# A change to a kernel

A Trainium2 kernel in Tile. Each change is traced through the code before it is run; then its result is given, and at the end why.

## The inputs

From the reference program:

~~~python
D_MODEL = 1024
BATCH = 1
SEQ = 512
DEPTH = 1
MEM_LEN = 256
CHUNK = 128
A_GROUPS = 8
A_WIDTH = D_MODEL
A_GROUP_DIM = A_WIDTH // A_GROUPS
SB_HEADS = 8
SB_HEAD_DIM = D_MODEL // SB_HEADS
SB_WIDTH = SB_HEADS * SB_HEAD_DIM
Q_BLOCK = 128
MEM_HEADS = 4
MEM_HEAD_DIM = 128
MEM_WIDTH = MEM_HEADS * MEM_HEAD_DIM
N_EXPERTS = 64
TOP_K = 8
N_GROUPS = 8
TOPK_GROUPS = 4
EXPERT_HIDDEN = 256
SHARED_HIDDEN = 256
ROUTED_SCALE = 2.5
MOE_BLOCK = 256
LN_EPS = 1e-5
ALPHA = (2 * DEPTH) ** 0.25
BETA = (8 * DEPTH) ** -0.25
IN_WIDTH = 2 * A_WIDTH + 3 * SB_WIDTH + 2 * D_MODEL
kernel_name = "hybrid_gmlp_stickbreak_mem_moe_deepnorm"
_drawn_inputs = setup_inputs
def setup_inputs(seed: int = 0) -> dict:
    key = jax.random.key(seed)
    ks = jax.random.split(key, 32)
    f32 = jnp.float32
    def nrm(k, shape, scale):
        return jax.random.normal(k, shape, f32) * scale
    return {
        "x": nrm(ks[0], (BATCH, SEQ, D_MODEL), 1.0),
        "mem": nrm(ks[1], (BATCH, MEM_LEN, D_MODEL), 1.0),
        "ln_in_g": 1.0 + nrm(ks[2], (D_MODEL,), 0.02),
        "ln_in_b": nrm(ks[3], (D_MODEL,), 0.02),
        "w_in": nrm(ks[4], (DEPTH, D_MODEL, IN_WIDTH), D_MODEL ** -0.5),
        "b_in": nrm(ks[5], (DEPTH, IN_WIDTH), 0.02),
        "ln_v_g": 1.0 + nrm(ks[6], (DEPTH, A_WIDTH), 0.02),
        "ln_v_b": nrm(ks[7], (DEPTH, A_WIDTH), 0.02),
        "w_spatial": nrm(ks[8], (DEPTH, A_GROUPS, CHUNK, CHUNK), CHUNK ** -0.5),
        "b_spatial": 1.0 + nrm(ks[9], (DEPTH, A_GROUPS, CHUNK), 0.02),
        "w_out": nrm(ks[10], (DEPTH, D_MODEL, D_MODEL), BETA * D_MODEL ** -0.5),
        "ln1_g": 1.0 + nrm(ks[11], (DEPTH, D_MODEL), 0.02),
        "ln1_b": nrm(ks[12], (DEPTH, D_MODEL), 0.02),
        "w_mem_q": nrm(ks[13], (DEPTH, D_MODEL, MEM_WIDTH), D_MODEL ** -0.5),
        "w_mem_kv": nrm(ks[14], (DEPTH, D_MODEL, 2 * MEM_WIDTH), D_MODEL ** -0.5),
        "w_mem_o": nrm(ks[15], (DEPTH, MEM_WIDTH, D_MODEL), BETA * MEM_WIDTH ** -0.5),
        "ln2_g": 1.0 + nrm(ks[16], (DEPTH, D_MODEL), 0.02),
        "ln2_b": nrm(ks[17], (DEPTH, D_MODEL), 0.02),
        "w_router": nrm(ks[18], (DEPTH, D_MODEL, N_EXPERTS), D_MODEL ** -0.5),
        "router_bias": nrm(ks[19], (DEPTH, N_EXPERTS), 0.01),
        "w_exp_gate": nrm(ks[20], (DEPTH, N_EXPERTS, D_MODEL, EXPERT_HIDDEN), D_MODEL ** -0.5),
        "w_exp_up": nrm(ks[21], (DEPTH, N_EXPERTS, D_MODEL, EXPERT_HIDDEN), D_MODEL ** -0.5),
        "w_exp_down": nrm(ks[22], (DEPTH, N_EXPERTS, EXPERT_HIDDEN, D_MODEL), BETA * EXPERT_HIDDEN ** -0.5),
        "w_sh_gate": nrm(ks[23], (DEPTH, D_MODEL, SHARED_HIDDEN), D_MODEL ** -0.5),
        "w_sh_up": nrm(ks[24], (DEPTH, D_MODEL, SHARED_HIDDEN), D_MODEL ** -0.5),
        "w_sh_down": nrm(ks[25], (DEPTH, SHARED_HIDDEN, D_MODEL), BETA * SHARED_HIDDEN ** -0.5),
        "ln3_g": 1.0 + nrm(ks[26], (DEPTH, D_MODEL), 0.02),
        "ln3_b": nrm(ks[27], (DEPTH, D_MODEL), 0.02),
    }
def setup_inputs(seed=0):
    import zlib
    import numpy as np
    out = dict(_drawn_inputs(seed))
    spreads = {}
    factors = {'ln_v_g': 3.783, 'ln_v_b': 4.184, 'b_spatial': 4.178, 'ln3_g': 2.801, 'ln3_b': 3.118}
    for name, (base, spread) in spreads.items():
        noise = np.random.default_rng([zlib.crc32(name.encode()), seed]).standard_normal(out[name].shape)
        drawn = base * np.exp(spread * noise) if base else spread * noise
        out[name] = __import__('jax').numpy.asarray(drawn.astype(out[name].dtype))
    for name, factor in factors.items():
        out[name] = (out[name] * factor).astype(out[name].dtype)
    return out
~~~

## The kernel

This version passes the check below.

~~~python
from contextlib import ExitStack
from itertools import chain
import concourse.bass as bass
import concourse.tile as tile
from concourse import mybir
from concourse.masks import make_identity
from concourse._compat import with_exitstack
FT = mybir.dt.float32
FR = mybir.dt.float32r
BF = mybir.dt.bfloat16
I32 = mybir.dt.int32
AF = mybir.ActivationFunctionType
OP = mybir.AluOpType
PSUM = bass.MemoryType.PSUM
DRAM = bass.MemoryType.DRAM
T = 512
D = 1024
KC = 8
NCH = 4
H = 8
MH = 4
ML = 256
NE = 64
EH = 256
ALPHA = 2.0 ** 0.25
EPS = 1e-5
SCALE = 128.0 ** -0.5
NEG = -1e30
def _pairs(first, last, part):
    out, e, owed = [], first, 0.0
    while e < last - 1:
        if owed >= 1.0:
            out.append(e)
            owed -= 2.0 * (1.0 - part)
            e += 2
        else:
            owed += part
            e += 1
    return out
RA, RP = 3, 7
PAIRS = _pairs(4, 62, 0.55)
@with_exitstack
def decoder_layer(ctx: ExitStack, tc: tile.TileContext, I, out, dbg=None):
    nc = tc.nc
    dbg = dbg or {}
    cp = ctx.enter_context(tc.tile_pool(name="cp", bufs=1, reuse_waits="tile"))
    wq = ctx.enter_context(tc.tile_pool(name="wq", bufs=4, reuse_waits="tile"))
    pp = ctx.enter_context(tc.tile_pool(name="pp", bufs=1, space=PSUM))
    dp = ctx.enter_context(tc.tile_pool(name="dp", bufs=1, space=DRAM))
    sm = ctx.enter_context(tc.tile_pool(name="sm", bufs=4, reuse_waits="tile"))
    wr = ctx.enter_context(tc.tile_pool(name="wr", bufs=1, reuse_waits="tile"))
    ring = Ring(wr, 4)
    xx = ctx.enter_context(tc.tile_pool(name="xx", bufs=1, reuse_waits="tile"))
    xp_ctx = ctx.enter_context(ExitStack())
    xp = xp_ctx.enter_context(tc.tile_pool(name="xp", bufs=1, reuse_waits="tile"))
    x2d = dp.tile([T, D], FT, name="x2d")
    accs = [dp.tile([T, D], FT, name="acc%d" % i) for i in range(2)]
    x2dv = x2d.rearrange("(c t) d -> t c d", t=128)
    accv = [a.rearrange("(c t) d -> t c d", t=128) for a in accs]
    def accps(i=None):
        return pp.tile([128, 512], FT, name="acc", tag="a", bufs=4)
    def trps():
        return pp.tile([128, 512], FT, name="trp", tag="b", bufs=2)
    def zps():
        return pp.tile([128, 512], FT, name="zp", tag="c", bufs=2)
    idf = cp.tile([128, 128], FT, name="idf")
    make_identity(nc, idf)
    mhalf = cp.tile([128, 1], FT, name="mhalf")
    nc.vector.memset(mhalf, -0.5)
    def bcast(src, n):
        return bass.AP(tensor=src.tensor, offset=src.offset, ap=[[0, 128], [1, n]])
    def split(hi, lo, src):
        return nc.scalar.copy(hi, src), nc.vector.tensor_sub(lo, src, hi.bitcast(FT))
    def mm3(ps, s, m, start, stop):
        nc.tensor.matmul(ps, s[0], m[0], start=start, stop=False)
        nc.tensor.matmul(ps, s[0], m[1], start=False, stop=False)
        nc.tensor.matmul(ps, s[1], m[0], start=False, stop=stop)
    def wpieces(view, K, N):
        per = min(K, 2048 // N)
        kk = max(1, 1024 // N)
        raw = []
        for k0 in range(0, K, per):
            raw.append(ring.tile([128, per, N]))
            nc.sync.dma_start(raw[-1], view[:, k0:k0 + per])
        for k0, r in zip(range(0, K, per), raw):
            for k1 in range(0, per, kk):
                hi = wq.tile([128, kk, N], FR, name="whi", tag="h")
                lo = wq.tile([128, kk, N], FR, name="wlo", tag="l")
                split(hi, lo, r[:, k1:k1 + kk])
                for j in range(kk):
                    yield k0 + k1 + j, (hi[:, j], lo[:, j])
    def resident(view, K, N):
        return [w for _, w in wpieces(view, K, N)]
    def ln_load(g, b):
        gt = xx.tile([128, D], FT, name="lng", tag="t0")
        bt = xx.tile([128, D], FT, name="lnb", tag="t1")
        nc.sync.dma_start(gt, bcast(g, D))
        nc.sync.dma_start(bt, bcast(b, D))
        return gt, bt
    def layer_norm(dst, src, gb):
        st = sm.tile([128, 2, 6], FT, name="st", tag="st")
        for j in range(2):
            nc.vector.bn_stats(st[:, j], src[:, j * 512:(j + 1) * 512])
        mv = sm.tile([128, 2], FT, name="mv", tag="mv")
        nc.vector.bn_aggr(mv, st)
        rs = sm.tile([128, 1], FT, name="rs", tag="rs")
        nc.vector.tensor_scalar(rs, mv[:, 1:2], EPS, None, op0=OP.add)
        nc.gpsimd.tensor_tensor(rs, rs, mhalf, op=OP.pow)
        nc.vector.scalar_tensor_tensor(dst, src, mv[:, 0:1], gb[0], op0=OP.subtract, op1=OP.mult)
        nc.vector.scalar_tensor_tensor(dst, dst, rs, gb[1], op0=OP.mult, op1=OP.add)
    xTh = xp.tile([128, KC, T], FR, name="xTh", tag="xTh")
    xTl = xp.tile([128, KC, T], FR, name="xTl", tag="xTl")
    X = [xx.tile([128, D], FT, name="X%d" % c, tag="x%d" % c) for c in range(NCH)]
    def residual(c, n0, ps, sums):
        sl = X[c][:, n0:n0 + 512]
        nc.vector.scalar_tensor_tensor(sl, sl, ALPHA, ps, op0=OP.mult, op1=OP.add,
                                       accum_out=sums[:, c, n0 // 512:n0 // 512 + 1])
    def norm_in(c, gb, junk):
        nm = sm.tile([128, 1], FT, name="nm", tag="nm")
        nc.scalar.activation(junk, X[c], AF.Identity, accum_out=nm)
        nc.vector.tensor_scalar(nm, nm, -1.0 / D, None, op0=OP.mult)
        norm_tail(c, nm, gb, junk)
    def residual_norm(c, sums, gb, junk):
        nm = sm.tile([128, 1], FT, name="nm", tag="nm")
        nc.vector.tensor_scalar(nm, sums[:, c, 0:1], sums[:, c, 1:2], -1.0 / D, op0=OP.add, op1=OP.mult)
        return norm_tail(c, nm, gb, junk)
    def norm_tail(c, nm, gb, junk):
        sq = sm.tile([128, 1], FT, name="sq", tag="sq")
        nc.scalar.activation(junk, X[c], AF.Square, bias=nm, accum_out=sq)
        nc.vector.tensor_scalar(sq, sq, 1.0 / D, EPS, op0=OP.mult, op1=OP.add)
        nc.gpsimd.tensor_tensor(sq, sq, mhalf, op=OP.pow)
        nc.vector.scalar_tensor_tensor(X[c], X[c], nm, gb[0], op0=OP.add, op1=OP.mult)
        return nc.vector.scalar_tensor_tensor(X[c], X[c], sq, gb[1], op0=OP.mult, op1=OP.add)
    def xs(k, c):
        return xTh[:, k, c * 128:(c + 1) * 128], xTl[:, k, c * 128:(c + 1) * 128]
    def xm(k):
        return xTh[:, k], xTl[:, k]
    def transpose_split(hi, lo, src, c):
        sv = src.rearrange("t (p k) -> t k p", k=KC)
        for k0 in range(0, KC, 4):
            ps = trps().rearrange("p (k t) -> p k t", k=4)
            for k in range(4):
                nc.tensor.transpose(ps[:, k], sv[:, k0 + k], idf)
            sl = (slice(None), slice(k0, k0 + 4), slice(c * 128, (c + 1) * 128))
            last = split(hi[sl], lo[sl], ps)
        return last
    Kf = xx.tile([128, MH, ML], FT, name="Kf", tag="t2")
    Vf = xx.tile([128, 2, 512], FT, name="Vf", tag="t3")
    xv = I["x"][0].rearrange("(c t) d -> t c d", t=128)
    with tc.tile_pool(name="pk", bufs=1, reuse_waits="tile") as pk:
        mth = pk.tile([128, KC, ML], FR, name="mth")
        mtl = pk.tile([128, KC, ML], FR, name="mtl")
        mts = []
        w_kv = I["w_mem_kv"][0].rearrange("(p k) n -> p k n", k=KC)
        for c in range(2):
            mt = pk.tile([128, D], FT, name="mt", tag="mt", bufs=2)
            nc.sync.dma_start(mt, I["mem"][0, c * 128:(c + 1) * 128])
            mts.append(mt)
        for c in range(2):
            on_act, on_dve = transpose_split(mth, mtl, mts[c], c)
        wk = wpieces(w_kv[:, :, 0:512], KC, 512)
        with tc.issue_after(on_act.ins), tc.issue_after(on_dve.ins):
            w0 = next(wk)
        for c in range(NCH):
            nc.sync.dma_start(X[c], xv[:, c])
        gb = ln_load(I["ln_in_g"], I["ln_in_b"])
        junk = pk.tile([128, D], FT, name="junk")
        brow = pk.tile([56, 128], FT, name="brow")
        acc = [accps() for _ in range(MH)]
        for k, w in chain([w0], wk):
            if k == 4:
                nc.sync.dma_start(brow, I["b_in"][0].rearrange("(j p) -> j p", p=128))
            for j in range(MH):
                js = slice(j * 128, (j + 1) * 128)
                mm3(acc[j][:, 0:ML], (w[0][:, js], w[1][:, js]), (mth[:, k], mtl[:, k]), k == 0, k == KC - 1)
        for j in range(MH):
            nc.scalar.copy(Kf[:, j], acc[j][:, 0:ML])
        bps = zps()
        nc.tensor.transpose(bps[:, 0:56], brow, idf[0:56, 0:56])
        bcol = cp.tile([128, 56], FT, name="bcol")
        nc.vector.tensor_copy(bcol, bps[:, 0:56])
        for c in range(NCH):
            norm_in(c, gb, junk)
            transpose_split(xTh, xTl, X[c], c)
        acc = [accps() for _ in range(2)]
        for k, w in wpieces(w_kv[:, :, 512:1024], KC, 512):
            for c in range(2):
                cs = slice(c * 128, (c + 1) * 128)
                mm3(acc[c], (mth[:, k, cs], mtl[:, k, cs]), w, k == 0, k == KC - 1)
        for c in range(2):
            nc.scalar.copy(Vf[:, c], acc[c])
    w_in = I["w_in"][0].rearrange("(p k) n -> p k n", k=KC)
    def proj_tok(view, N, evac):
        acc = [accps() for _ in range(NCH)]
        for k, w in wpieces(view, KC, N):
            for c in range(NCH):
                mm3(acc[c][:, 0:N], xs(k, c), w, k == 0, k == KC - 1)
        for c in range(NCH):
            evac(c, acc[c][:, 0:N])
    def proj_feat(view, N, evac):
        nb = N // 128
        acc = [accps() for _ in range(nb)]
        for k, w in wpieces(view, KC, N):
            for j in range(nb):
                s = (w[0][:, j * 128:(j + 1) * 128], w[1][:, j * 128:(j + 1) * 128])
                mm3(acc[j], s, xm(k), k == 0, k == KC - 1)
        for j in range(nb):
            evac(j, acc[j])
    nmask = cp.tile([128, 128], FT, name="nmask")
    nc.vector.memset(nmask, 0.0)
    nc.gpsimd.affine_select(nmask, nmask, pattern=[[-1, 128]], base=0, channel_multiplier=1,
                            compare_op=OP.is_gt, fill=NEG)
    ones = cp.tile([128, 1], FT, name="ones")
    nc.vector.memset(ones, 1.0)
    yp_ctx = ctx.enter_context(ExitStack())
    yq = yp_ctx.enter_context(tc.tile_pool(name="yq", bufs=1, reuse_waits="tile"))
    Y = [yq.tile([128, T], FT, name="Y%d" % h, tag="y%d" % h) for h in range(H)]
    with tc.tile_pool(name="pb", bufs=1, reuse_waits="tile") as pb:
        ATh = pb.tile([128, NCH, T], FR, name="ATh")
        ATl = pb.tile([128, NCH, T], FR, name="ATl")
        nc.vector.memset(ATh[:, 3, 256:384].bitcast(FT), 0.0)
        nc.vector.memset(ATl[:, 3, 256:384].bitcast(FT), 0.0)
        def fm_split(tag, base, dst):
            def evac(j, ps):
                hi = pb.tile([128, T], FR, name=tag + "h", tag=tag + "h", bufs=2)
                lo = pb.tile([128, T], FR, name=tag + "l", tag=tag + "l", bufs=2)
                b = bcol[:, base + j:base + j + 1]
                nc.scalar.activation(hi, ps, AF.Identity, bias=b)
                nc.vector.scalar_tensor_tensor(lo, ps, b, hi.bitcast(FT), op0=OP.add, op1=OP.subtract)
                dst.append((hi, lo))
            return evac
        def attend(h, q, k, v):
            for i in range(NCH):
                n = 128 * (i + 1)
                nn = max(n, 256)
                tq = slice(i * 128, n)
                zp = zps()
                mm3(zp[:, 0:nn], (q[0][:, tq], q[1][:, tq]), (k[0][:, 0:nn], k[1][:, 0:nn]), True, True)
                nc.vector.tensor_tensor(zp[:, tq], zp[:, tq], nmask, op=OP.add)
                be = pb.tile([128, T], FT, name="be", tag="be", bufs=2)
                sy = pb.tile([128, T + 1], FT, name="sy", tag="sy", bufs=1)
                qq = pb.tile([128, T], FT, name="qq", tag="qq", bufs=1)
                nc.scalar.activation(be[:, 0:n], zp[:, 0:n], AF.Sigmoid, scale=SCALE)
                nc.scalar.activation(sy[:, 0:n], zp[:, 0:n], AF.Sigmoid, scale=-SCALE)
                nc.vector.memset(sy[:, n:n + 1], 1.0)
                nc.vector.tensor_tensor_scan(qq[:, 0:n][:, ::-1], sy[:, 1:n + 1][:, ::-1], ones.to_broadcast([128, n]),
                                             1.0, op0=OP.mult, op1=OP.mult)
                nc.vector.tensor_tensor(be[:, 0:n], be[:, 0:n], qq[:, 0:n], op=OP.mult)
                ps = trps().rearrange("p (j t) -> p j t", j=4)
                for j in range(i + 1):
                    nc.tensor.transpose(ps[:, j], be[:, j * 128:(j + 1) * 128], idf)
                split(ATh[:, 0:i + 1, tq], ATl[:, 0:i + 1, tq], ps[:, 0:i + 1])
            yp = zps()
            for j in range(NCH):
                t0 = min(128 * j, 256)
                mm3(yp[:, t0:T], (v[0][:, j], v[1][:, j]), (ATh[:, j, t0:T], ATl[:, j, t0:T]),
                    j == 0, j == NCH - 1)
            nc.vector.tensor_tensor(Y[h], Y[h], yp, op=OP.mult)
        for hp in range(H // 2):
            c0 = hp * 256
            qs, ks = [], []
            proj_feat(w_in[:, :, 2 * D + c0:2 * D + c0 + 256], 256, fm_split("q", 16 + 2 * hp, qs))
            proj_feat(w_in[:, :, 3 * D + c0:3 * D + c0 + 256], 256, fm_split("k", 24 + 2 * hp, ks))
            vh = pb.tile([128, NCH, 256], FR, name="vh", tag="vh")
            vl = pb.tile([128, NCH, 256], FR, name="vl", tag="vl")
            bvb = pb.tile([128, 256], FT, name="bvb", tag="bvb", bufs=2)
            nc.scalar.dma_start(bvb, bcast(I["b_in"][0, 4 * D + c0:4 * D + c0 + 256], 256))
            def v_evac(c, ps):
                nc.vector.tensor_tensor(ps, ps, bvb, op=OP.add)
                split(vh[:, c], vl[:, c], ps)
            proj_tok(w_in[:, :, 4 * D + c0:4 * D + c0 + 256], 256, v_evac)
            def gate_evac(j, ps):
                h = 2 * hp + j
                nc.scalar.activation(Y[h], ps, AF.Sigmoid, bias=bcol[:, 48 + h:49 + h])
            proj_feat(w_in[:, :, 6 * D + c0:6 * D + c0 + 256], 256, gate_evac)
            for j in range(2):
                dl = slice(j * 128, (j + 1) * 128)
                attend(2 * hp + j, qs[j], ks[j], (vh[:, :, dl], vl[:, :, dl]))
    up_ctx = ctx.enter_context(ExitStack())
    up = up_ctx.enter_context(tc.tile_pool(name="up", bufs=1, reuse_waits="tile"))
    U = [up.tile([128, T], FT, name="U%d" % h, tag="u%d" % h) for h in range(H)]
    with tc.tile_pool(name="pa", bufs=1, reuse_waits="tile") as pa:
        V = pa.tile([128, NCH, D], FT, name="V")
        bva = pa.tile([128, D], FT, name="bva")
        nc.scalar.dma_start(bva, bcast(I["b_in"][0, D:2 * D], D))
        bsp = pa.tile([128, H, 128], FT, name="bsp")
        nc.scalar.dma_start(bsp.rearrange("p g t -> p (g t)"), bcast(I["b_spatial"][0], D))
        wsp = pa.tile([128, H, 128], FT, name="wsp")
        nc.scalar.dma_start(wsp, I["w_spatial"][0].rearrange("g t s -> t g s"))
        gbv = ln_load(I["ln_v_g"], I["ln_v_b"])
        def v_block(n0):
            def evac(c, ps):
                sl = V[:, c, n0:n0 + 512]
                nc.vector.tensor_tensor(sl, ps, bva[:, n0:n0 + 512], op=OP.add)
                nc.scalar.activation(sl, sl, AF.Gelu)
            proj_tok(w_in[:, :, D + n0:D + n0 + 512], 512, evac)
        def u_block(n0):
            def evac(j, ps):
                h = n0 // 128 + j
                nc.scalar.activation(U[h], ps, AF.Gelu, bias=bcol[:, h:h + 1])
            proj_feat(w_in[:, :, n0:n0 + 512], 512, evac)
        v_block(0)
        v_block(512)
        wT = pa.tile([128, H, 128], FT, name="wT")
        for g in range(H):
            nc.gpsimd.affine_select(wsp[:, g], wsp[:, g], pattern=[[-1, 128]], base=0,
                                    channel_multiplier=1, compare_op=OP.is_ge, fill=0.0)
        for g0 in range(0, H, 4):
            ps = trps().rearrange("p (k t) -> p k t", k=4)
            for g in range(4):
                nc.tensor.transpose(ps[:, g], wsp[:, g0 + g], idf)
            nc.vector.tensor_copy(wT[:, g0:g0 + 4], ps)
        for c in range(NCH):
            layer_norm(V[:, c], V[:, c], gbv)
        u_block(0)
        u_block(512)
        for g in range(H):
            ps = zps().rearrange("p (c t) -> p c t", c=NCH)
            for c in range(NCH):
                nc.tensor.matmul(ps[:, c], V[:, c, g * 128:(g + 1) * 128], wT[:, g],
                                 start=True, stop=True)
            tm = pa.tile([128, NCH, 128], FT, name="tm", tag="tm", bufs=2)
            nc.vector.tensor_tensor(tm, ps, bsp[:, g][:, None, :].to_broadcast([128, NCH, 128]), op=OP.add)
            uv = U[g].rearrange("p (c t) -> p c t", c=NCH)
            nc.vector.tensor_tensor(uv, uv, tm, op=OP.mult)
    w2x = ctx.enter_context(tc.tile_pool(name="w2x", bufs=1, side="right", reuse_waits="tile"))
    kv_ctx = ctx.enter_context(ExitStack())
    kvp = kv_ctx.enter_context(tc.tile_pool(name="kvp", bufs=1, side="right", reuse_waits="tile"))
    KTh = kvp.tile([128, MH, ML], FR, name="KTh")
    KTl = kvp.tile([128, MH, ML], FR, name="KTl")
    Vl = kvp.tile([128, 2, 512], FR, name="Vl")
    with tc.tile_pool(name="pm", bufs=1, reuse_waits="tile") as pm:
        gb1 = ln_load(I["ln1_g"], I["ln1_b"])
        M = []
        def ga_block(n0):
            def evac(j, ps):
                h = n0 // 128 + j
                sg = pm.tile([128, T], FT, name="sg", tag="sg", bufs=2)
                nc.scalar.activation(sg, ps, AF.Sigmoid, bias=bcol[:, 40 + h:41 + h])
                nc.vector.tensor_tensor(sg, sg, U[h], op=OP.mult)
                nc.vector.tensor_tensor(sg, sg, Y[h], op=OP.add)
                M.append((up.tile([128, T], FR, name="Mh%d" % h, tag="u%d" % h),
                          yq.tile([128, T], FR, name="Ml%d" % h, tag="y%d" % h)))
                split(*M[h], sg)
                if "mT" in dbg:
                    nc.sync.dma_start(dbg["mT"][h * 128:(h + 1) * 128], sg)
            proj_feat(w_in[:, :, 5 * D + n0:5 * D + n0 + 512], 512, evac)
        ga_block(0)
        ga_block(512)
        split(KTh, KTl, Kf)
        Vh = xx.tile([128, 2, 512], FR, name="Vh", tag="t2")
        split(Vh, Vl, Vf)
        w_out = I["w_out"][0].rearrange("(k p) n -> p k n", p=128)
        sums = pm.tile([128, NCH, 2], FT, name="sums")
        junk = pm.tile([128, D], BF, name="junk")
        acc = [accps() for _ in range(NCH)]
        for k, w in wpieces(w_out[:, :, 0:512], KC, 512):
            for c in range(NCH):
                cs = slice(c * 128, (c + 1) * 128)
                mm3(acc[c], (M[k][0][:, cs], M[k][1][:, cs]), w, k == 0, k == KC - 1)
        for c in range(NCH):
            residual(c, 0, acc[c], sums)
        wo = resident(w_out[:, :, 512:1024], KC, 512)
        for c in range(NCH):
            cs = slice(c * 128, (c + 1) * 128)
            ps = accps()
            for k in range(KC):
                mm3(ps, (M[k][0][:, cs], M[k][1][:, cs]), wo[k], k == 0, k == KC - 1)
            residual(c, 512, ps, sums)
            residual_norm(c, sums, gb1, junk)
            transpose_split(xTh, xTl, X[c], c)
    up_ctx.close()
    yp_ctx.close()
    if "x1" in dbg:
        [nc.sync.dma_start(dbg["x1"][c * 128:(c + 1) * 128], X[c]) for c in range(NCH)]
    ring.add(w2x, 2)
    rp_ctx = ctx.enter_context(ExitStack())
    rt = rp_ctx.enter_context(tc.tile_pool(name="rt", bufs=1, reuse_waits="tile"))
    iota1 = cp.tile([128, 128], FT, name="iota1")
    nc.gpsimd.iota(iota1, pattern=[[1, 128]], base=1, channel_multiplier=0,
                   allow_small_or_imprecise_dtypes=True)
    posm = cp.tile([128, NCH, NE], FT, name="posm")
    PL = 5
    pay = cp.tile([128, NCH, NE, PL], BF, name="pay")
    cnt = cp.tile([128, NE], FT, name="cnt")
    wroh = rt.tile([128, KC, NE], FR, name="wroh")
    wrol = rt.tile([128, KC, NE], FR, name="wrol")
    rb = rt.tile([128, NE], FT, name="rb")
    nc.scalar.dma_start(rb, bcast(I["router_bias"], NE))
    before = rt.tile([128, 128], BF, name="before")
    nc.vector.memset(before, 1.0)
    nc.gpsimd.affine_select(before, before, pattern=[[1, 128]], base=0, channel_multiplier=-1,
                            compare_op=OP.is_gt, fill=0.0)
    onesb = rt.tile([128, 128], BF, name="onesb")
    nc.vector.memset(onesb, 1.0)
    nc.gpsimd.iota(pay[:, :, :, 0], pattern=[[0, NCH], [0, NE]], base=0, channel_multiplier=1,
                   allow_small_or_imprecise_dtypes=True)
    nc.gpsimd.iota(pay[:, :, :, 1], pattern=[[128, NCH], [0, NE]], base=-1024, channel_multiplier=0,
                   allow_small_or_imprecise_dtypes=True)
    Mb = rt.tile([128, NCH, NE], BF, name="Mb")
    W = rt.tile([128, NCH, NE], FT, name="W")
    G12 = rt.tile([128, NCH, 12], FT, name="G12")
    nc.vector.memset(G12, NEG)
    g8 = rt.tile([128, NCH, 8], FT, name="g8")
    def route(c0):
        cc = slice(c0, c0 + 2)
        ts = slice(c0 * 128, c0 * 128 + 256)
        lT = zps()[0:NE, 0:256]
        for k in range(KC):
            mm3(lT, (wroh[:, k], wrol[:, k]), (xTh[:, k, ts], xTl[:, k, ts]), k == 0, k == KC - 1)
        lTs = rt.tile([NE, 256], FT, name="lTs")
        nc.scalar.copy(lTs, lT)
        lg = zps()[:, 0:2 * NE].rearrange("p (c e) -> p c e", c=2)
        for i in range(2):
            nc.tensor.transpose(lg[:, i], lTs[:, i * 128:(i + 1) * 128], idf[0:NE, 0:NE])
        sc = rt.tile([128, 2, NE], FT, name="sc")
        nc.scalar.activation(sc, lg, AF.Sigmoid)
        se = rt.tile([128, 2, NE], FT, name="se")
        nc.vector.tensor_tensor(se, sc, rb[:, None, :].to_broadcast([128, 2, NE]), op=OP.add)
        m8 = rt.tile([128, 2, 8, 8], FT, name="m8")
        for i in range(2):
            for g in range(8):
                nc.vector.max(m8[:, i, g], se[:, i, g * 8:(g + 1) * 8])
        nc.vector.tensor_tensor(G12[:, cc, 0:8], m8[:, :, :, 0], m8[:, :, :, 1], op=OP.add)
        for i in range(2):
            nc.vector.max(g8[:, c0 + i], G12[:, c0 + i, 0:8])
        nc.vector.memset(g8[:, cc, 4:8], NEG)
        gr = rt.tile([128, 2, 12], FT, name="gr")
        for i in range(2):
            nc.vector.match_replace(gr[:, i], g8[:, c0 + i], G12[:, c0 + i], -NEG)
        gk = rt.tile([128, 2, 8], FT, name="gk")
        nc.vector.tensor_scalar(gk, gr[:, :, 0:8], -NEG, NEG, op0=OP.is_lt, op1=OP.mult)
        sev = se.rearrange("p c (g e) -> p (c g) e", g=8)
        gkv = gk.rearrange("p c g -> p (c g)")
        nc.vector.tensor_tensor(sev, sev, gkv[:, :, None].to_broadcast([128, 16, 8]), op=OP.add)
        t8 = rt.tile([128, 2, 8], FT, name="t8")
        su = rt.tile([128, 2], FT, name="su2")
        for i in range(2):
            nc.vector.max(t8[:, i], se[:, i])
            nc.vector.match_replace(se[:, i], t8[:, i], se[:, i], -NEG)
        nc.vector.tensor_scalar(Mb[:, cc], se, -NEG, None, op0=OP.is_ge)
        for i in range(2):
            nc.vector.scalar_tensor_tensor(W[:, c0 + i], se[:, i], -NEG, sc[:, i], op0=OP.is_ge, op1=OP.mult,
                                           accum_out=su[:, i:i + 1])
        nc.vector.reciprocal(su, su)
        nc.vector.scalar_tensor_tensor(W[:, cc], W[:, cc], 2.5, su[:, :, None].to_broadcast([128, 2, NE]),
                                       op0=OP.mult, op1=OP.mult)
        nc.vector.tensor_copy(pay[:, cc, :, 2], W[:, cc])
        nc.vector.tensor_tensor(W[:, cc], W[:, cc], pay[:, cc, :, 2], op=OP.subtract)
        nc.vector.tensor_copy(pay[:, cc, :, 3], W[:, cc])
        nc.vector.tensor_tensor(pay[:, cc, :, 4], W[:, cc], pay[:, cc, :, 3], op=OP.subtract)
    with tc.tile_pool(name="pc", bufs=1, reuse_waits="tile") as pc:
        gb2 = ln_load(I["ln2_g"], I["ln2_b"])
        wro = pc.tile([128, KC, NE], FT, name="wro")
        nc.scalar.dma_start(wro, I["w_router"][0].rearrange("(p k) n -> p k n", k=KC))
        split(wroh, wrol, wro)
        sums = pc.tile([128, NCH, 2], FT, name="sums")
        junk = pc.tile([128, D], BF, name="junk")
        QTh = pc.tile([128, MH, T], FR, name="QTh")
        QTl = pc.tile([128, MH, T], FR, name="QTl")
        wqm = resident(I["w_mem_q"][0].rearrange("(p k) n -> p k n", k=KC), KC, 512)
        def mem_q(hf, j):
            hs = slice(hf * 256, (hf + 1) * 256)
            js = slice(j * 128, (j + 1) * 128)
            ps = accps()[:, 0:256]
            for k in range(KC):
                mm3(ps, (wqm[k][0][:, js], wqm[k][1][:, js]), (xTh[:, k, hs], xTl[:, k, hs]),
                    k == 0, k == KC - 1)
            nc.scalar.activation(QTh[:, j, hs], ps, AF.Copy, scale=-SCALE)
            nc.vector.scalar_tensor_tensor(QTl[:, j, hs], ps, -SCALE, QTh[:, j, hs].bitcast(FT),
                                           op0=OP.mult, op1=OP.subtract)
        def softmax(hf, h):
            exs = []
            for c in range(2):
                cs = slice(hf * 256 + c * 128, hf * 256 + (c + 1) * 128)
                zp = zps()
                mm3(zp[:, 0:ML], (QTh[:, h, cs], QTl[:, h, cs]), (KTh[:, h], KTl[:, h]), True, True)
                mx = sm.tile([128, 1], FT, name="mx", tag="mx")
                nc.vector.tensor_reduce(out=mx, in_=zp[:, 0:ML], op=OP.min, axis=mybir.AxisListType.X)
                ex = pc.tile([128, ML], FT, name="ex", tag="ex", bufs=3)
                su = sm.tile([128, 1], FT, name="su", tag="su")
                nc.scalar.activation(ex, zp[:, 0:ML], AF.Exp, scale=-1.0, bias=mx, accum_out=su)
                nc.vector.reciprocal(su, su)
                nc.vector.tensor_scalar(ex, ex, su, None, op0=OP.mult)
                exs.append(ex)
            return exs
        def weights_T(exs):
            PTh = pc.tile([128, 2, 256], FR, name="PTh", tag="PTh", bufs=2)
            PTl = pc.tile([128, 2, 256], FR, name="PTl", tag="PTl", bufs=2)
            ps = trps().rearrange("p (j t) -> p j t", j=2)
            for c in range(2):
                for j in range(2):
                    nc.tensor.transpose(ps[:, j, c * 128:(c + 1) * 128], exs[c][:, j * 128:(j + 1) * 128], idf)
            split(PTh, PTl, ps)
            return PTh, PTl
        def values(hf, h, P):
            hs = slice(hf * 256, (hf + 1) * 256)
            op = accps()[:, 0:256]
            ds_ = slice(h * 128, (h + 1) * 128)
            for j in range(2):
                mm3(op, (Vh[:, j, ds_], Vl[:, j, ds_]), (P[0][:, j], P[1][:, j]), j == 0, j == 1)
            split(QTh[:, h, hs], QTl[:, h, hs], op)
        def mem_o(c, n0):
            cs = slice(c * 128, (c + 1) * 128)
            ps = accps()
            for k in range(MH):
                w = (wo[k][0][:, n0:n0 + 512], wo[k][1][:, n0:n0 + 512])
                mm3(ps, (QTh[:, k, cs], QTl[:, k, cs]), w, k == 0, k == MH - 1)
            residual(c, n0, ps, sums)
        def norm(c):
            last = residual_norm(c, sums, gb2, junk)
            nc.scalar.dma_start(x2dv[:, c], X[c])
            return last
        def finish(c):
            transpose_split(xTh, xTl, X[c], c)
            ax = pc.tile([128, D], FT, name="ax", tag="ax", bufs=1)
            nc.scalar.activation(ax, X[c], AF.Copy, scale=ALPHA)
            nc.scalar.dma_start(accv[0][:, c], ax)
        for j in range(MH - 1):
            mem_q(0, j)
        fill = [lambda j=j: mem_q(1, j) for j in range(MH)]
        wo = []
        def load_wo():
            wo.extend(resident(I["w_mem_o"][0].rearrange("(k p) n -> p k n", p=128), MH, D))
        fill2 = [lambda: mem_o(0, 0), lambda: (mem_o(0, 512), norm(0)),
                 lambda: mem_o(1, 0), lambda: (mem_o(1, 512), norm(1))]
        fill += fill2
        heads = [(hf, h) for hf in range(2) for h in range(MH)]
        z = softmax(*heads[0])
        mem_q(0, MH - 1)
        for i, (hf, h) in enumerate(heads):
            P = weights_T(z)
            if i + 1 < len(heads):
                z = softmax(*heads[i + 1])
            fill[i]()
            values(hf, h, P)
            if i == MH - 1:
                load_wo()
        finish(0)
        mem_o(2, 0)
        mem_o(2, 512)
        norm(2)
        finish(1)
        mem_o(3, 0)
        mem_o(3, 512)
        last = norm(3)
        with tc.issue_after(last.ins):
            route(0)
        finish(2)
        finish(3)
        route(2)
    if "x2" in dbg:
        [nc.sync.dma_start(dbg["x2"][c * 128:(c + 1) * 128], X[c]) for c in range(NCH)]
    if "W" in dbg:
        nc.sync.dma_start(dbg["W"].rearrange("(c t) e -> t c e", t=128), W)
    pps = zps()
    for c in range(NCH):
        o = pps[:, c * NE:(c + 1) * NE]
        nc.tensor.matmul(o, before, Mb[:, c], start=True, stop=c == 0)
        for cc in range(c):
            nc.tensor.matmul(o, onesb, Mb[:, cc], start=False, stop=cc == c - 1)
    nc.vector.scalar_tensor_tensor(posm, pps[:, 0:NCH * NE].rearrange("p (c e) -> p c e", c=NCH), 1.0, Mb,
                                   op0=OP.add, op1=OP.mult)
    cps = zps()
    for c in range(NCH):
        nc.tensor.matmul(cps[:, 0:NE], onesb, Mb[:, c], start=c == 0, stop=c == NCH - 1)
    nc.vector.tensor_copy(cnt, cps[:, 0:NE])
    def shared():
        with tc.tile_pool(name="sh", bufs=1, reuse_waits="tile") as sh:
            HTh = sh.tile([128, 2, T], FR, name="HTh")
            HTl = sh.tile([128, 2, T], FR, name="HTl")
            wsg = resident(I["w_sh_gate"][0].rearrange("(p k) n -> p k n", k=KC), KC, EH)
            wsu = resident(I["w_sh_up"][0].rearrange("(p k) n -> p k n", k=KC), KC, EH)
            for hf in range(2):
                hs = slice(hf * 256, (hf + 1) * 256)
                for j in range(2):
                    js = slice(j * 128, (j + 1) * 128)
                    pg, pu = accps()[:, 0:256], accps()[:, 0:256]
                    for w, ps in ((wsg, pg), (wsu, pu)):
                        for k in range(KC):
                            mm3(ps, (w[k][0][:, js], w[k][1][:, js]), (xTh[:, k, hs], xTl[:, k, hs]),
                                k == 0, k == KC - 1)
                    SG = sh.tile([128, 256], FT, name="SG", tag="SG", bufs=2)
                    nc.scalar.activation(SG, pg, AF.Silu)
                    nc.vector.tensor_tensor(SG, SG, pu, op=OP.mult)
                    split(HTh[:, j, hs], HTl[:, j, hs], SG)
            stage = xp.tile([128, NCH, D], FT, name="stage", tag="xTh")
            with tc.issue_after(mark[0].ins):
                for c in range(NCH):
                    hi = xx.tile([128, D], FR, name="Xh%d" % c, tag=("t0", "t2", "x0", "x2")[c])
                    if c < NCH - 1:
                        lo = xx.tile([128, D], FR, name="Xl%d" % c, tag=("t1", "t3", "x1")[c])
                    else:
                        lo = xp.tile([128, D], FR, name="lo", tag="xTl")
                    split(hi, lo, X[c])
                    xhl.append((hi, lo))
                t = xx.tile([128, D], FR, name="Xl3", tag="x3")
                nc.scalar.copy(t, lo)
                xhl[-1] = (hi, t)
            wsd = resident(I["w_sh_down"][0].rearrange("(k p) n -> p k n", p=128), 2, D)
            for c in range(NCH):
                cs = slice(c * 128, (c + 1) * 128)
                ys = stage[:, c]
                for n0 in (0, 512):
                    ps = accps()
                    for k in range(2):
                        w = (wsd[k][0][:, n0:n0 + 512], wsd[k][1][:, n0:n0 + 512])
                        mm3(ps, (HTh[:, k, cs], HTl[:, k, cs]), w, k == 0, k == 1)
                    nc.scalar.copy(ys[:, n0:n0 + 512], ps)
                nc.scalar.dma_start(accv[1][:, c], ys)
    kv_ctx.close()
    w2a = ctx.enter_context(tc.tile_pool(name="w2a", bufs=1, side="right", reuse_waits="tile"))
    ea = ctx.enter_context(tc.tile_pool(name="ea", bufs=2, side="right", reuse_waits="tile"))
    late = []
    mark = [None]
    xgs = []
    for i in range(4):
        t = ea.tile([128, D], FT, name="xg%d" % i, tag="xg%d" % i, bufs=1)
        nc.gpsimd.memset(t, 0.0)
        xgs.append(t)
    def gather(idx):
        xg = xgs.pop(0)
        nc.gpsimd.indirect_dma_start(out=xg, out_offset=None, in_=x2d,
                                     in_offset=bass.IndirectOffsetOnAxis(ap=idx, axis=0),
                                     bounds_check=T - 1, oob_is_err=False)
        return xg
    def load_gu(gate_v, up_v):
        halves = []
        for k0 in (0, 4):
            t = ring.tile([128, 2, 4, EH])
            for j, v in enumerate((gate_v, up_v)):
                nc.sync.dma_start(t[:, j], v[:, k0:k0 + 4])
            halves.append(t)
        return halves
    def load_d(down_v):
        t = ring.tile([128, 2, D])
        nc.sync.dma_start(t, down_v)
        return t
    def block_x(xg, slot):
        xb = late[1][:, slot]
        transpose_split(xb[:, :, 0], xb[:, :, 1], xg, 0)
        xgs.append(xg)
    def block_up(wgu, slot, half, hp):
        x = late[1][:, slot]
        for k0 in range(4 * half, 4 * half + 4, 2):
            hi = wq.tile([128, 2, 2, EH], FR, name="ehi", tag="h")
            lo = wq.tile([128, 2, 2, EH], FR, name="elo", tag="l")
            split(hi, lo, wgu[half][:, :, k0 - 4 * half:k0 - 4 * half + 2].rearrange("p g k n -> p k g n"))
            for j in range(2):
                k = k0 + j
                m = (hi[:, j].rearrange("p g n -> p (g n)"), lo[:, j].rearrange("p g n -> p (g n)"))
                mm3(hp, (x[:, k, 0], x[:, k, 1]), m, k == 0, k == KC - 1)
    def block_h(hp, gate):
        hh = late[0].tile([128, EH], FT, name="hh", tag="hh")
        nc.scalar.activation(hh, hp[:, 0:EH], AF.Silu)
        mark[0] = nc.vector.scalar_tensor_tensor(hh, hp[:, EH:2 * EH], gate, hh, op0=OP.mult, op1=OP.mult)
        hv = hh.rearrange("t (p k) -> t k p", k=2)
        hps = zps().rearrange("p (k t) -> p k t", k=4)
        for k in range(2):
            nc.tensor.transpose(hps[:, k], hv[:, k], idf)
        hth = late[0].tile([128, 2, 128], FR, name="hth", tag="hth")
        htl = late[0].tile([128, 2, 128], FR, name="htl", tag="htl")
        split(hth, htl, hps[:, 0:2])
        return hth, htl
    def down_split(wd):
        w = []
        for k in range(2):
            hi = wq.tile([128, D], FR, name="dhi", tag="h")
            lo = wq.tile([128, D], FR, name="dlo", tag="l")
            split(hi, lo, wd[:, k])
            w.append((hi, lo))
        return w
    def block_down(w, h, idx, acc):
        yps = [accps(), accps()]
        for k in range(2):
            for j in range(2):
                js = slice(j * 512, (j + 1) * 512)
                mm3(yps[j], (h[0][:, k], h[1][:, k]), (w[k][0][:, js], w[k][1][:, js]), k == 0, k == 1)
        ys = late[0].tile([128, D], FT, name="ys", tag="ys")
        nc.scalar.copy(ys[:, 0:512], yps[0])
        nc.scalar.copy(ys[:, 512:1024], yps[1])
        nc.gpsimd.indirect_dma_start(out=accs[acc], out_offset=bass.IndirectOffsetOnAxis(ap=idx, axis=0),
                                     in_=ys, in_offset=None, bounds_check=T - 1, oob_is_err=False,
                                     compute_op=OP.add)
    EB = 8
    idxs = ea.tile([128, NE + 1], I32, name="idxs", bufs=1)
    gates = ea.tile([128, NE + 1], FT, name="gates", bufs=1)
    def finish_lists(lps, e0, n):
        sl = slice(e0, e0 + n)
        gl = ea.tile([128, 2, EB], FT, name="gl", tag="gl")
        nc.vector.tensor_copy(gl[:, :, 0:n], lps[:, :, 0:4:2].rearrange("p e j -> p j e"))
        nc.vector.scalar_tensor_tensor(idxs[:, sl], lps[:, :, 1], 1024.0, gl[:, 0, 0:n], op0=OP.add, op1=OP.add)
        nc.vector.tensor_tensor(gl[:, 1, 0:n], gl[:, 1, 0:n], lps[:, :, 3], op=OP.add)
        mark[0] = nc.vector.tensor_tensor(gates[:, sl], gl[:, 1, 0:n], lps[:, :, 4], op=OP.add)
    def entry(e):
        i = column[e]
        return idxs[:, i:i + 1], gates[:, i:i + 1]
    def onehots(oh, e):
        nc.vector.tensor_tensor(oh, iota1[:, None, :].to_broadcast([128, NCH, 128]),
                                posm[:, :, e:e + 1].to_broadcast([128, NCH, 128]), op=OP.is_equal)
    def list_mm(lps, oh, e):
        for c in range(NCH):
            nc.tensor.matmul(lps, oh[:, c], pay[:, c, e], start=c == 0, stop=c == NCH - 1)
    def lists(es):
        n = len(es)
        lps = zps()[:, 0:n * PL].rearrange("p (e j) -> p e j", e=n)
        for i, e in enumerate(es):
            oh = ea.tile([128, NCH, 128], BF, name="oh", tag="oh", bufs=3)
            onehots(oh, e)
            list_mm(lps[:, i], oh, e)
        finish_lists(lps, column[es[0]], n)
    queue = list(range(NE))
    pairs = {e: e + 1 for e in PAIRS}
    second = set(pairs.values())
    plain = [e for e in queue if e not in pairs and e not in second]
    column = {e: i for i, e in enumerate(plain + [e for p in pairs.items() for e in p] + [None])}
    queue.insert(next(i for i in range(NE - 8, 0, -1) if i not in second), None)
    fetch = [e for e in queue if e is None or e in plain]
    wg_v = I["w_exp_gate"][0].rearrange("e (p k) n -> p e k n", k=KC)
    wu_v = I["w_exp_up"][0].rearrange("e (p k) n -> p e k n", k=KC)
    wd_v = I["w_exp_down"][0].rearrange("e (p k) n -> p e k n", k=2)
    oend = cp.tile([128, NE], FT, name="oend")
    obeg = cp.tile([128, NE], FT, name="obeg")
    eio = cp.tile([128, NE], FT, name="eio")
    jj = cp.tile([128, 1], FT, name="jj")
    novi = cp.tile([1, 1], I32, name="novi")
    def overflow_tables():
        nc.gpsimd.iota(eio, pattern=[[1, NE]], base=0, channel_multiplier=0, allow_small_or_imprecise_dtypes=True)
        nc.vector.tensor_scalar(obeg, cnt, 128.0, None, op0=OP.is_gt)
        for lim in (256.0, 384.0):
            nc.vector.scalar_tensor_tensor(obeg, cnt, lim, obeg, op0=OP.is_gt, op1=OP.add)
        nc.vector.tensor_tensor_scan(oend, obeg, ones.to_broadcast([128, NE]), 0.0, op0=OP.add, op1=OP.mult)
        nc.vector.tensor_tensor(obeg, oend, obeg, op=OP.subtract)
        nc.vector.memset(jj, 0.0)
        nc.vector.tensor_scalar(novi, oend[0:1, NE - 1:NE], 1.0, None, op0=OP.max)
    def overflow_list(op_):
        sel = op_.tile([128, NE], FT, name="sel")
        nc.vector.tensor_scalar(sel, oend, jj, None, op0=OP.is_gt)
        nc.vector.scalar_tensor_tensor(sel, obeg, jj, sel, op0=OP.is_le, op1=OP.mult)
        t1 = op_.tile([128, NE], FT, name="t1")
        base = op_.tile([128, 1], FT, name="base")
        nc.vector.scalar_tensor_tensor(t1, obeg, -1.0, sel, op0=OP.add, op1=OP.mult, accum_out=base)
        nc.vector.scalar_tensor_tensor(base, jj, base, jj, op0=OP.subtract, op1=OP.bypass)
        iob = op_.tile([128, 128], FT, name="iob")
        nc.vector.tensor_scalar(base, base, 128.0, None, op0=OP.mult)
        nc.vector.tensor_scalar(iob, iota1, base, None, op0=OP.add)
        eid = op_.tile([128, 1], FT, name="eid")
        nc.vector.scalar_tensor_tensor(t1, eio, 1.0, sel, op0=OP.mult, op1=OP.mult, accum_out=eid)
        eii = op_.tile([1, 1], I32, name="eii")
        nc.vector.tensor_copy(eii, eid[0:1])
        ps4 = op_.tile([128, NCH], FT, name="ps4")
        ps20 = op_.tile([128, NCH, PL], FT, name="ps20")
        pb20 = op_.tile([128, NCH, PL], BF, name="pb20")
        for c in range(NCH):
            nc.vector.scalar_tensor_tensor(t1, posm[:, c], 1.0, sel, op0=OP.mult, op1=OP.mult,
                                           accum_out=ps4[:, c:c + 1])
            for j in range(PL):
                nc.vector.scalar_tensor_tensor(t1, pay[:, c, :, j], 1.0, sel, op0=OP.mult, op1=OP.mult,
                                               accum_out=ps20[:, c, j:j + 1])
        nc.vector.tensor_copy(pb20, ps20)
        oh = op_.tile([128, NCH, 128], BF, name="oh2")
        lps = zps()[:, 0:PL].rearrange("p (e j) -> p e j", e=1)
        for c in range(NCH):
            nc.vector.tensor_scalar(oh[:, c], iob, ps4[:, c:c + 1], None, op0=OP.is_equal)
            nc.tensor.matmul(lps[:, 0], oh[:, c], pb20[:, c], start=c == 0, stop=c == NCH - 1)
        finish_lists(lps, column[None], 1)
        nc.vector.tensor_scalar(jj, jj, 1.0, None, op0=OP.add)
        return eii
    def views(e):
        return [v[:, e] for v in (wg_v, wu_v, wd_v)]
    def overflow_views(eii):
        er = nc.sync.value_load(eii[0:1, 0:1], min_val=0, max_val=NE - 1)
        return [v[:, bass.ds(er, 1)].rearrange("p e k n -> p (e k) n") for v in (wg_v, wu_v, wd_v)]
    AHEAD = 4
    gx = {}
    lists(plain[0:AHEAD])
    for e in plain[0:AHEAD]:
        gx[e] = gather(entry(e)[0])
    lists(plain[AHEAD:EB])
    overflow_tables()
    xhl = []
    shared()
    ring.add(w2a, 2, RA)
    rp_ctx.close()
    xp_ctx.close()
    w2b_ctx = ctx.enter_context(ExitStack())
    w2b = w2b_ctx.enter_context(tc.tile_pool(name="w2b", bufs=1, reuse_waits="tile"))
    ring.add(w2b, 2, RP)
    ep = w2b_ctx.enter_context(tc.tile_pool(name="ep", bufs=2, reuse_waits="tile"))
    late += [ep, ep.tile([128, 2, KC, 2, 128], FR, name="xb", bufs=1)]
    opl = w2b_ctx.enter_context(tc.tile_pool(name="opl", bufs=1, reuse_waits="tile"))
    N = len(queue)
    done = [AHEAD, EB]
    def fetch_next():
        i, n = done
        if i == len(fetch):
            return
        e = fetch[i]
        if e is None:
            with tc.issue_after(mark[0].ins):
                ovx.append(overflow_list(opl))
        gx[e] = gather(entry(e)[0])
        done[0] += 1
        if n < len(plain) and len([f for f in fetch[i + 1:i + 3] if f in plain[n:]]):
            lists(plain[n:n + EB])
            done[1] += EB
    def pair_x(es, slot):
        oh = opl.tile([128, NCH, 2, 128], FR, name="oh2")
        lps = zps()[:, 0:2 * PL].rearrange("p (e j) -> p e j", e=2)
        for i, e in enumerate(es):
            ob = ea.tile([128, NCH, 128], BF, name="oh", tag="oh", bufs=3)
            onehots(ob, e)
            list_mm(lps[:, i], ob, e)
            nc.scalar.copy(oh[:, :, (slot + i) % 2], ob)
        finish_lists(lps, column[es[0]], 2)
        for k in range(KC):
            ps = trps().rearrange("p (j n) -> p j n", j=2)
            for j in range(2):
                for c in range(NCH):
                    s = xhl[c][j]
                    nc.tensor.matmul(ps[:, j], s.rearrange("t (p k) -> t k p", k=KC)[:, k],
                                     oh[:, c].rearrange("p e t -> p (e t)"), start=c == 0, stop=c == NCH - 1)
            dst = late[1][:, :, k].rearrange("p e j t -> p j e t")
            src = ps.rearrange("p j (e t) -> p j e t", e=2)
            if k % 4 == 3:
                nc.vector.tensor_copy(dst, src)
            else:
                nc.scalar.copy(dst, src)
    def block_views(n):
        return overflow_views(ovx[0]) if queue[n] is None else views(queue[n])
    def prepare_x(n):
        e = queue[n]
        if e in pairs:
            pair_x((e, pairs[e]), n % 2)
        elif e not in second:
            block_x(gx.pop(e), n % 2)
            fetch_next()
    def target(n):
        return (n + 1) % 2 if n < N - 2 else 0
    ovx = []
    vs = block_views(0)
    gu = load_gu(*vs[0:2])
    prepare_x(0)
    prev = None
    for n in range(N):
        idx, gt = entry(queue[n])
        hp = accps()
        block_up(gu, n % 2, 0, hp)
        if prev:
            h = block_h(prev[1], prev[3])
        block_up(gu, n % 2, 1, hp)
        down_v = vs[2]
        if n + 1 < N:
            vs = block_views(n + 1)
            gu = load_gu(*vs[0:2])
        if prev:
            wd = down_split(prev[0])
        if n + 1 < N:
            prepare_x(n + 1)
        if prev:
            block_down(wd, h, prev[2], target(n - 1))
        prev = (load_d(down_v), hp, idx, gt)
        if n == N - 1:
            for c in range(NCH):
                X[c] = xx.tile([128, D], FT, name="y%d" % c, tag="x%d" % c)
                nc.sync.dma_start(X[c], accv[1][:, c])
            fg, fb, junk = [xx.tile([128, D], FT, name="fin%d" % i, tag="t%d" % i) for i in range(3)]
            nc.scalar.dma_start(fg, bcast(I["ln3_g"], D))
            nc.scalar.dma_start(fb, bcast(I["ln3_b"], D))
    block_down(down_split(prev[0]), block_h(prev[1], prev[3]), prev[2], 0)
    nov = nc.values_load(novi[0:1, 0:1], min_val=1, max_val=32)
    with tc.For_i(1, nov, 1):
        eii = overflow_list(opl)
        idx, gt = entry(None)
        xg = gather(idx)
        vs = overflow_views(eii)
        gu, wd = load_gu(*vs[0:2]), load_d(vs[2])
        block_x(xg, 0)
        hp = accps()
        block_up(gu, 0, 0, hp)
        block_up(gu, 0, 1, hp)
        block_down(down_split(wd), block_h(hp, gt), idx, 0)
    ov_ = out[0].rearrange("(c t) d -> t c d", t=128)
    for c in range(NCH):
        nc.gpsimd.dma_start(X[c], accv[0][:, c], accum_op=OP.add)
    for c in range(NCH):
        if c:
            norm_in(c, (fg, fb), junk) if c != 2 else layer_norm(X[c], X[c], (fg, fb))
        else:
            layer_norm(X[c], X[c], (fg, fb))
        nc.scalar.dma_start(ov_[:, c], X[c])
class Ring:
    def __init__(self, pool, n):
        self.slots, self.n = [], 0
        self.add(pool, n)
    def add(self, pool, n, at=0):
        self.slots[at:at] = [(pool, "w%d" % (self.n + i)) for i in range(n)]
        self.n += n
    def tile(self, shape):
        pool, tag = self.slots.pop(0)
        self.slots.append((pool, tag))
        return pool.tile(shape, FT, name="wraw", tag=tag, bufs=1)
_INS = ["x", "mem", "ln_in_g", "ln_in_b", "w_in", "b_in", "ln_v_g", "ln_v_b", "w_spatial", "b_spatial",
        "w_out", "ln1_g", "ln1_b", "w_mem_q", "w_mem_kv", "w_mem_o", "ln2_g", "ln2_b",
        "w_router", "router_bias", "w_exp_gate", "w_exp_up", "w_exp_down",
        "w_sh_gate", "w_sh_up", "w_sh_down", "ln3_g", "ln3_b"]
def kernel(**inputs):
    import numpy as np
    import concourse.bacc as bacc
    from concourse.bass_utils import run_bass_kernel_spmd
    nc = bacc.Bacc("TRN2", target_bir_lowering=False, num_devices=1)
    arrays, aps = {}, {}
    for name in _INS:
        a = np.ascontiguousarray(inputs[name])
        arrays["in_%s_dram" % name] = a
        aps[name] = nc.dram_tensor("in_%s_dram" % name, a.shape, mybir.dt.from_np(a.dtype),
                                   kind="ExternalInput").ap()
    out = nc.dram_tensor("out_0_dram", (1, T, D), FT, kind="ExternalOutput").ap()
    with tile.TileContext(nc) as tc:
        decoder_layer(tc, aps, out)
    r = run_bass_kernel_spmd(nc, [arrays], core_ids=[0])
    return r.results[0]["out_0_dram"]
~~~

## The check

Each version is built for the chip and then run in the instruction-level simulator with its race detector on. The run must end, and the outputs must be finite and agree with the reference within bounds. A version can fail by a data race, a semaphore race, a deadlock, NaN or inf, wrong values, a read of memory that it has not written, or a refusal by the build. The simulator fills memory that was never written with NaN and refuses most reads of bytes that still belong to an earlier tile. Tile gives a tile its slot at its first write; tiles of one tag take their slots in the order in which the code first writes them, while other ready work may be reordered; a deadlock over slots is found when the kernel is built.

## Change 1, to the kernel above

~~~diff
--- before.py
+++ after.py
@@ -759,13 +759,15 @@
                                                accum_out=ps20[:, c, j:j + 1])
         nc.vector.tensor_copy(pb20, ps20)
         oh = op_.tile([128, NCH, 128], BF, name="oh2")
+        for c in range(NCH):
+            nc.vector.tensor_scalar(oh[:, c], iob, ps4[:, c:c + 1], None, op0=OP.is_equal)
+        nc.vector.tensor_scalar(jj, jj, 1.0, None, op0=OP.add)
+        return eii, oh, pb20
+    def overflow_entry(oh, pb20):
         lps = zps()[:, 0:PL].rearrange("p (e j) -> p e j", e=1)
         for c in range(NCH):
-            nc.vector.tensor_scalar(oh[:, c], iob, ps4[:, c:c + 1], None, op0=OP.is_equal)
             nc.tensor.matmul(lps[:, 0], oh[:, c], pb20[:, c], start=c == 0, stop=c == NCH - 1)
         finish_lists(lps, column[None], 1)
-        nc.vector.tensor_scalar(jj, jj, 1.0, None, op0=OP.add)
-        return eii
     def views(e):
         return [v[:, e] for v in (wg_v, wu_v, wd_v)]
     def overflow_views(eii):
@@ -796,16 +798,18 @@
         if i == len(fetch):
             return
         e = fetch[i]
+        if i + 1 < len(fetch) and fetch[i + 1] is None:
+            with tc.issue_after(mark[0].ins):
+                ovx.extend(overflow_list(opl))
         if e is None:
-            with tc.issue_after(mark[0].ins):
-                ovx.append(overflow_list(opl))
+            overflow_entry(*ovx[1:])
         gx[e] = gather(entry(e)[0])
         done[0] += 1
         if n < len(plain) and len([f for f in fetch[i + 1:i + 3] if f in plain[n:]]):
             lists(plain[n:n + EB])
             done[1] += EB
     def pair_x(es, slot):
-        oh = opl.tile([128, NCH, 2, 128], FR, name="oh2")
+        oh = opl.tile([128, NCH, 2, 128], FR, name="ohp")
         lps = zps()[:, 0:2 * PL].rearrange("p (e j) -> p e j", e=2)
         for i, e in enumerate(es):
             ob = ea.tile([128, NCH, 128], BF, name="oh", tag="oh", bufs=3)
@@ -870,7 +874,8 @@
     block_down(down_split(prev[0]), block_h(prev[1], prev[3]), prev[2], 0)
     nov = nc.values_load(novi[0:1, 0:1], min_val=1, max_val=32)
     with tc.For_i(1, nov, 1):
-        eii = overflow_list(opl)
+        eii, *ov = overflow_list(opl)
+        overflow_entry(*ov)
         idx, gt = entry(None)
         xg = gather(idx)
         vs = overflow_views(eii)
~~~

### Trace

1. Hunks in order.
 - `overflow_list`: the four `is_equal` writes of `oh` stay, the matmuls and `finish_lists` leave, `jj` is bumped, and `eii, oh, pb20` is returned.
 - New `overflow_entry(oh, pb20)`: takes a `zps()` bank (tag "c", 2 bufs), runs four matmuls, then `finish_lists` into column `column[None]` of `idxs` and `gates`.
 - `fetch_next`: the list is built one fetch before the `None` entry; `ovx` becomes three items.
 - `pair_x`: its `opl` tile is renamed "ohp", so it no longer shares a slot with "oh2".
 - Runtime loop: calls both halves in sequence.

2. When does each half run? `_pairs(4, 62, 0.55)` by hand: e=4 and 5 raise `owed` to 1.1, so 6 is appended, leaving 0.2. Then 10, 14, 17, 21 follow. At e=23, `owed` goes from 0.45 to about 1.0, giving 24 or, by rounding, 25. Both paths append 28 next with 0.3 left. After that come 32, 35, 39, 43, 46, 50, 54, 57. That is 15 pairs and 34 plain experts.
 `queue.insert` searches down from 56. The seconds near it are 55 and 58, so `None` goes in at position 56, before expert 56. In `fetch`, expert 53 is index 27, `None` is 28, and 56 is 29; the length is 35.

3. Does the look-ahead condition fire exactly once and in time? `done[0]` starts at 4 and rises by 1 per call, so i takes every value from 4 to 34. On the first call, i=4, `fetch[5]` is not `None`. At i=27, `fetch[28] is None` holds, so `ovx.extend(...)` gives `[eii, oh, pb20]`. At i=28, `overflow_entry(*ovx[1:])` receives `oh, pb20`. At i=34, `i + 1 < len(fetch)` is false and guards the index. It fires once, one call before its use.

4. What lies between the two calls? Call i is made while preparing `fetch[i-4]`: i=27 while preparing expert 45, i=28 while preparing expert 48. Between them stands `pair_x((46, 47), ...)`. Under the old names it would request a second "oh2" tile from a one-buffer pool while the overflow `oh` still awaited its matmuls. Would that be a cycle over slots? It would, since the matmuls are written after the pair's first write, and their `zps()` tile comes in tag "c" after the `hps` of block 46, which needs the pair's tile. The diff gives the pair tile `name="ohp"`.
 Are slots keyed by name when no tag is given? `pk` holds `mth` and `mtl`, two live tiles from a `bufs=1` pool, with no tag and under different names. Both are read together in `mm3`, so, likely, the name keys the slot. "ohp" and "oh2" are distinct, and the cycle does not arise.

5. Do the other tiles held over survive? `pb20` and `eii` are allocated only in `overflow_list`, whose next call is in the `For_i` loop. By then `overflow_entry` and `overflow_views(ovx[0])` have been written. `sel`, `t1`, `base`, `iob`, `eid`, `ps4` and `ps20` have all their readers inside `overflow_list`. Nothing waits on a later slot.

6. Who writes what `block_views` and `gather` read? `vs = block_views(n + 1)` for the `None` block runs at n=55 and reads `ovx[0]`, filled while preparing expert 45. `entry(None)` reads column 64 of `idxs` (35 experts' worth of list work does not touch it: 34 plain plus 30 paired columns are 0..63). It is written by `overflow_entry` immediately before `gather(entry(e)[0])`. The indirect DMA has its data dependency through Tile. `gates[:, 64]` is written by the same `finish_lists` call.

7. Is `jj` still right? Within `overflow_list` it is read by `sel` and `base`, and `iob` follows from `base`. The increment comes after all of them, and nothing in `overflow_entry` or `finish_lists` reads `jj`. The static block uses 0, the first loop trip uses 1, the last uses `nov - 1`. The values do not change.

8. Matmul and PSUM. `lps` is [128, 1, 5], the operands are bf16 [128,128] and [128,5], and the first matmul has `start=c == 0`. The Trainium skill's PSUM page says a first flag clears the bits of a whole bank per quadrant; only this one group uses the bank, and it is complete before `finish_lists` reads it. `zps()` is now taken in the second call, after `block_x` and after `block_h` has its `hps`; it is not held across `pair_x`, which takes one itself. Two buffers turn over without a hold.

9. The ordering edge. At i=27, `mark[0]` is a vector instruction already traced, from `block_h` or `finish_lists`. `issue_after` puts only later DVE instructions behind it, and it depends on nothing from `overflow_list`. `overflow_entry` is outside the block and keeps its data dependencies: the reads of `oh` and `pb20` after their DVE writes. No backwards edge exists.

10. Runtime loop: `eii, *ov = overflow_list(opl)` puts `[oh, pb20]` in `ov`; `overflow_entry(*ov)` precedes `entry(None)`. The order matches the old one except that the `is_equal` writes all precede the matmuls. The "oh2" slot was last used by the static block's matmuls, all before the loop.

11. Space: "oh2" used to share 4096 bytes; now `opl` holds 4096 plus 1024. The late stage, in bytes per partition with 32-byte padding:
 - `cp` 6496; `wq` 8 × 4096 = 32768; `sm` 4 × 256 = 1024; `wr` 32768; `xx` 32768.
 - `w2x`, `w2a`, `w2b`: 3 × 16384 = 49152.
 - `ea`: 16384 + 288 + 288 + 128 + 3072 = 20160.
 - `ep`: 16384 + 2048 + 2048 + 2048 + 8192 = 30720.
 - `opl`: 256 + 256 + 32 + 512 + 32 + 32 + 32 + 96 + 64 + 1024 + 4096 = 6432.
 The sum is 212288. The SBUF page of the Trainium skill gives 224 KiB less 16 KiB of descriptor scratch, about 208 KiB, or about 212,800. That leaves about 500 bytes. `xp`, `rt`, `yq`, `up` and `kvp` are closed by then. Builder-owned constants are not printed; a few [128,1] columns would fit, but the margin is thin.

12. Weighing. Values, slot order and producers all hold. The riskiest new access is the overflow `oh` held across `pair_x((46, 47))`, closed by `name="ohp"`. The remaining doubt is the margin of about 500 bytes, where an unseen allocation could turn the build away. The forecast is that the version passes.

Verdict before the run: it passes the check (chance of passing: 82 in 100).

### Result

The version passed the check.

## Why change 1 passed

A near version deadlocked:

~~~text
DeadlockException: Deadlock detected!
Tile fin0_13213 (needed by I-13216, InstDMACopy from kernel.py::872) is waiting for a slot of tag 't0' of pool 'xx' (bufs=1); all of that tag's slots are held by Xh0_5134.
Tile fin1_13214 (needed by I-13217, InstDMACopy from kernel.py::873) is waiting for a slot of tag 't1' of pool 'xx' (bufs=1); all of that tag's slots are held by Xl0_5135.
Tile oh_11422 (needed by I-11423, InstTensorTensor from kernel.py::699) is waiting for a slot of tag 'oh' (without tag= or offset=, a tile's tag is its name) of pool 'ea' (bufs=3); all of that tag's slots are held by oh_10922, oh_10929, oh_11415.
[cut]
~~~

From that version to this one:

~~~diff
--- before.py
+++ after.py
@@ -810,5 +810,5 @@
             done[1] += EB
     def pair_x(es, slot):
-        oh = opl.tile([128, NCH, 2, 128], FR, name="oh2")
+        oh = opl.tile([128, NCH, 2, 128], FR, name="ohp")
         lps = zps()[:, 0:2 * PL].rearrange("p (e j) -> p e j", e=2)
         for i, e in enumerate(es):
~~~

The risk is the overflow one-hot tile, now held between two fetches. `overflow_list` writes it when expert 45 is prepared; its matmuls, in `overflow_entry`, come when expert 48 is. `pair_x((46, 47), ...)` runs between and takes a one-hot tile from `opl`, where `bufs=1`. A tile without `tag=` or `offset=` uses its name as tag, as the message states. With the pair tile called `"ohp"`, the two have separate slots.

In the near version both were `"oh2"`. The pair's tile then needs a slot that is freed only by matmuls written after that pair. Likely chain: `nc.scalar.copy(oh[:, :, (slot + i) % 2], ob)` cannot start, so `ob` tiles stay held and the `ea` tag `oh` fills with `oh_10922`, `oh_10929`, `oh_11415`. The pair matmuls that read `xhl` never finish, so `Xh0_5134` and `Xl0_5135` keep tags `t0` and `t1` from `fin0_13213` and `fin1_13214`. The printed message shows these waits, but no line naming `oh2`; the rest is cut. In the kernel before the change the shared name was safe: the overflow matmuls stood inside `overflow_list`, before any later pair tile. That deadlock was found while building.

On a chip. No chip run of this version is shown, and a pass in the simulator leaves that open.

The trace in hindsight. The forecast was right. Step 4 decided it: it found the slot cycle and closed it with `name="ohp"`, and the near version's deadlock confirms it. Recounted: 15 pairs, 34 plain experts, `None` at fetch index 28, column 64, and 212288 bytes against about 212,800, leaving about 500. Two details are wrong, without effect on the forecast. Step 6 speaks of 35 experts' worth of list work, but columns 0..63 belong to 64 experts, 34 plain and 30 paired. Step 10 names the `is_equal` writes as the only change of order, but the increment of `jj` now also precedes the matmuls and `finish_lists`; as step 7 says, neither reads `jj`. Step 11 rested on unprinted builder allocations; the pass settles that the build fits. Step 4's reading that the name keys the slot is settled by the message.

To carry over. When a helper is split so that a tile outlives the call that wrote it, list every tile of the same tag, or of the same name where no tag or offset is given, first written before its last reader, and compare that count with `bufs`.
